# A change to a kernel

A Trainium2 kernel in raw Bass. Each change is traced through the code before it is run; then its result is given, and at the end why.

## The inputs

From the reference program:

~~~python
D_MODEL = 1024
BATCH = 1
SEQ = 256
DEPTH = 2
N_MIXERS = 2
N_HGRN_LAYERS = (DEPTH + 1) // 2
N_DSA_LAYERS = DEPTH // 2
HGRN_EXPAND = 128
HGRN_HEADS = D_MODEL // HGRN_EXPAND
HGRN_DK = HGRN_EXPAND
HGRN_DV = D_MODEL // HGRN_HEADS
HGRN_CHUNK = 32
ATT_HEADS = 16
ATT_HEAD_DIM = D_MODEL // ATT_HEADS
ATT_KV_HEADS = 2
ATT_GROUP = ATT_HEADS // ATT_KV_HEADS
IDX_HEADS = 8
IDX_HEAD_DIM = 64
TOPK_MAX = 256
Q_BLOCK = 128
DSA_SPLITS = (ATT_HEADS * ATT_HEAD_DIM, ATT_KV_HEADS * ATT_HEAD_DIM, ATT_KV_HEADS * ATT_HEAD_DIM,
              IDX_HEADS * IDX_HEAD_DIM, IDX_HEAD_DIM, IDX_HEADS)
DSA_IN_WIDTH = sum(DSA_SPLITS)
REL_BUCKETS = 32
REL_MAX_DIST = 128
D_FF = 2816
CONV_WIDTH = 3
EPS = 1e-6
NEG_BIG = -1e30
TINY = 1e-30
N_A_LAYERS = DEPTH // 2
N_B_LAYERS = DEPTH - N_A_LAYERS
CHUNK = 128
GMLP_HALF = 2 * D_MODEL
GMLP_GROUPS = 16
GMLP_GROUP_DIM = GMLP_HALF // GMLP_GROUPS
N_HEADS = 8
QK_NOPE = 128
QK_ROPE = 64
V_DIM = 128
KV_RANK = 256
Q_RANK = 512
def setup_inputs(seed=0):
    out = dict(first_inputs(seed))
    for name, value in second_inputs(seed + 1).items():
        if name != "x":
            out[name + "_2"] = value
    return out
def setup_inputs(seed=0):
    import zlib
    import numpy as np
    out = dict(_drawn_inputs(seed))
    spreads = {}
    factors = {'ffn_conv_b': 2.789,
     'ffn_post_g_2': 3.678,
     'mix_pre_g_2': 2.957,
     'gmlp_ln_g_2': 6.76,
     'gmlp_ln_b_2': 6.932,
     'gmlp_b_s_2': 4.459,
     'kv_norm_g_2': 4.174,
     'kv_a_norm_g_2': 4.549,
     'mla_q_norm_g_2': 8.0}
    for name, (base, spread) in spreads.items():
        noise = np.random.default_rng([zlib.crc32(name.encode()), seed]).standard_normal(out[name].shape)
        drawn = base * np.exp(spread * noise) if base else spread * noise
        out[name] = __import__('jax').numpy.asarray(drawn.astype(out[name].dtype))
    for name, factor in factors.items():
        out[name] = (out[name] * factor).astype(out[name].dtype)
    return out
~~~

## The kernel

This version passes the check below. Parts that the changes do not touch are left out, as marked.

~~~python
from contextlib import ExitStack
import numpy as np
import concourse.bass as bass
from concourse import mybir
ALU = mybir.AluOpType
ACT = mybir.ActivationFunctionType
F32 = mybir.dt.float32
F32R = mybir.dt.float32r
I32 = mybir.dt.int32
AX_X = mybir.AxisListType.X
P = 128
L = 256
TB = L // P
D = 1024
KT = D // P
FF = 2816
NF = FF // P
RING = 6
# ... lines 19 to 30 left out
G2 = 16
# ... lines 32 to 36 left out
VROW = {}
# ... lines 38 to 43 left out
CC = {}
# ... lines 45 to 76 left out
def two_blocks_kernel(nc, T, out):
# ... lines 78 to 141 left out
    with ExitStack() as ctx:
        def sb(name, shape, dt=F32):
            return ctx.enter_context(nc.sbuf_tensor(name, shape, dt))
# ... lines 145 to 149 left out
        x_hi = sb("x_hi", [P, KT, L], F32R)
        x_lo = sb("x_lo", [P, KT, L], F32R)
        h_hi = sb("h_hi", [P, 2, L], F32R)
        h_lo = sb("h_lo", [P, 2, L], F32R)
        H = sb("H", [P, TB, D])
        SQ = sb("SQ", [P, KT, L])
        gs = sb("gs", [P, 2, L])
        sl = sb("sl", [P, 2, L])
# ... lines 158 to 161 left out
        R = sb("R", [P, L])
        R2 = sb("R2", [P, L])
        RT = sb("RT", [P, L])
# ... lines 165 to 170 stand in the diff
        f_r = sb("f_r", [P, 2])
        r_tok = sb("r_tok", [P, 2])
# ... lines 173 to 176 left out
        eps6 = sb("eps6", [P, 1])
# ... lines 178 to 183 left out
        ps = ctx.enter_context(nc.psum_tensor("ps", [P, 8, 512], F32))
# ... lines 185 to 223 left out
        U, V2 = cut(0, G2, L), cut(4 * K1, 2, 2048)
        WS, WST = cut(8 * K1, G2, P), cut(10 * K1, G2, P)
# ... lines 226 to 230 left out
        kr = cut(4 * K1, L)
        cA = cut(4 * K1 + 256, 4, L)
# ... lines 233 to 235 left out
        c_ident = col(cst, CC["ident"], P)
# ... lines 237 to 241 left out
        vcol = lambda name, j: vec[:, VROW[name] + j:VROW[name] + j + 1]
        sq_flat = SQ[:, :, :].rearrange("p a b -> p (a b)")
        gain_rows = {"mid": cut(10 * K1, D), "p2": cut(11 * K1, D), "gp": cut(12 * K1, D), "p3": cut(10 * K1, D),
                     "p4": cut(11 * K1, D), "mp": cut(10 * K1, D), "p5": cut(11 * K1, D)}
        landed = [sem(f"landed{n}") for n in range(RING)]
        hi_done = sem("hi_done")
        lo_done = sem("lo_done")
        used = sem("used")
# ... lines 250 to 253 left out
        def S(name):
            if name not in sems:
                sems[name] = sem(name)
            return sems[name]
# ... lines 258 to 263 left out
        X_TILES = [("hg", 8), ("ffn0", 8), ("ds", 8), ("ffn1", 8), ("ffn2", 8), ("gm", 8), ("ffn3", 8), ("kv", 8), ("kc", 2),
                   ("ffn4", 8), ("ml", 8), ("mq", 4), ("ffn5", 8)]
        INNER = [("kc", 2), ("mq", 4)]
        TURNS = ["hg", "ffn0", "ds", "ffn1", "ffn2", "gm", "ffn3", "kv", "ml", "ffn5"]
        ROWS = TURNS[1:] + ["out"]
        POST = ["p2", "gp", "p3", "p4", "mp", "p5"]
        GAINS_IN = {"mid": 32, "p2": 32, "gp": 48, "p3": 80, "p4": 80, "mp": 112, "p5": 112}
# ... lines 271 to 276 stand in the diff
        def inner(what, n, v):
            i = [m for m, _ in INNER].index(n)
            return S(what), (sum(k for _, k in INNER[:i]) if what == "sq_act" else i) + v
        def once(what, n, per=1, v=1):
            return S(what), per * TURNS.index(n) + v
        def rows_of(n, v):
            return S("h_rows"), 4 * ROWS.index(n) + v
        def tile(what, f, v):
            return S(what), v + NF * (f - 2 if what == "plain_gs" else f)
# ... lines 286 to 289 left out
        def load(sp, c, srcs, n=0, c0=None):
            c0 = c if c0 is None else c0
            s = c0 % RING
            if c0 >= RING:
                sp.wait_ge(lo_done, c - RING + 1)
# ... lines 295 to 298 left out
        def split_hi(act, c0, n=0):
# ... lines 300 to 303 left out
            if c0 >= RING:
                act.wait_ge(used, c0 - RING + 1 + RING * n)
            nc.scalar.activation(w_hi[:, s, :], raw[:, s, :], ACT.Copy).then_inc(hi_done, 1)
        def split_lo(dve, c0, n=0):
# ... lines 308 to 310 left out
            dve.wait_ge(hi_done, c0 + 1 + RING * n)
            nc.vector.tensor_tensor(w_lo[:, s, :], raw[:, s, :], w_hi[:, s, :].bitcast(F32), ALU.subtract)\
                .then_inc(lo_done, 1)
# ... lines 314 to 319 left out
        def feat_tile(pe, o, c0, m0=0, K=KT, n=0, x_wait=None, xk=0):
            s = c0 % RING
            whi, wlo = wv(s, K)
            for k in range(K):
                if x_wait is not None:
                    pe.wait_ge(*x_tiles("x_lo_done", x_wait, k + 1))
# ... lines 326 to 336 stand in the diff
            return last
        ENDS = ["hgrn", "ffn0", "dsa", "ffn1", "ffn2", "gmlp", "ffn3", "ffn4", "mla", "ffn5"]
        ORDER = {n: BY_HALF if n in ("hgrn", "ffn0") else BY_ROWS for n in ENDS}
        def out_rows(pe, c0, hi, lo, first, last, name, part=(0, 1, 2, 3)):
            s = c0 % RING
            for i in part:
                tb, hf = ORDER[name][i]
                t = slice(tb * P, tb * P + P)
                f = slice(hf * 512, hf * 512 + 512)
                mm = mm3(pe, ps[:, 4 + 2 * tb + hf, :], hi[:, t], lo[:, t], w_hi[:, s, f], w_lo[:, s, f], first, last)
                if last and i < 3:
                    mm.then_inc(S("acc_bank"), 1)
            return mm
# ... lines 350 to 353 left out
                engine.wait_ge(used, start[name] + size[name])
# ... lines 355 to 387 stand in the diff
            nc.vector.reciprocal(r_tok[:, :], rt[:, :]).then_inc(S("row_r"), 1)
            dve.wait_ge(*once("row_r", n))
# ... lines 390 to 396 stand in the diff
                mm = pe.matmul(ps[:, R_BANK[n], tb * P:tb * P + P], ones[:, 0:P], diag[:, tb, :], start=True, stop=True)
            mm.then_inc(S("spread"), 1)
        def dve_spread(dve, n):
            dve.wait_ge(*once("spread", n))
            nc.vector.tensor_copy(R[:, :], ps[:, R_BANK[n], 0:L]).then_inc(S("r_done"), 1)
# ... lines 402 to 407 left out
        def act_root(act, n, src, width):
            act.wait_ge(*inner("sum_done", n, 1))
            nc.scalar.activation(RT[:, :], src, ACT.Sqrt, bias=eps6[:, 0:1], scale=1.0 / width).then_inc(S("root_done"), 1)
# ... lines 411 to 414 left out
        def act_post(act, n, name, factor=1.0):
# ... lines 416 to 423 stand in the diff
                    nc.scalar.activation(f_rt[:, tb:tb + 1], f_sq[:, tb, 1:2], ACT.Sqrt, bias=f_b[:, tb:tb + 1],
                                         scale=1.0 / (D * factor ** 2)).then_inc(S("f_rt"), 1)
        def dve_post(dve, n, name, factor=1.0):
            p = POST.index(n)
# ... lines 428 to 442 stand in the diff
                for hf in range(2):
                    f = slice(hf * 512, hf * 512 + 512)
                    nc.vector.scalar_tensor_tensor(H[:, tb, f], sq_flat[:, tb * D + hf * 512:tb * D + hf * 512 + 512],
                                                   f_r[:, tb:tb + 1], H[:, tb, f], ALU.mult, ALU.add).then_inc(S("h_rows"), 1)
        FN = [f"ffn{f}" for f in range(6)]
        def tile_chunk(c0, i0):
# ... lines 449 to 471 left out
        def ffn_pe(pe, f):
            c0 = start[FN[f]]
            n_ = FN[f]
            conv = f < 2
            gate_read, up_read = ("gate_read", "up_read") if conv else ("plain_gs", "hid")
            def up_part(i, n, i0):
                par = i0 % 2
                c = tile_chunk(c0, i0)
                for what, read in enumerate((gate_read, up_read)):
                    pe.wait_ge(lo_done, c + what + 1 + RING * n)
                    if i0 >= 2:
                        pe.wait_ge(*tile(read, f, i - 1))
# ... lines 484 to 495 stand in the diff
            if f != 4:
                pe_spread(pe, n_)
            up_part(1, 0, 1)
            up_part(2, 0, 2)
            if f != 4:
                pe.wait_ge(*once("r_done", n_))
            down_part(0, 0, 0, c0 + 6)
            with pe.Fori(1, 10) as n:
                for i0 in (3, 4):
                    up_part(2 * n + i0 - 2, n - 1, i0)
# ... lines 506 to 513 stand in the diff
        def ffn_act(act, f):
            c0 = start[FN[f]]
            n_ = FN[f]
            conv = f < 2
            def high(i, par):
                act.wait_ge(*tile("hid", f, i + 1))
                nc.scalar.activation(h_hi[:, par, :], hid[:, par, :], ACT.Copy).then_inc(S("hid_hi"), 1)
            def it(i, n, i0):
                par = i0 % 2
# ... lines 523 to 532 left out
                act.wait_ge(*tile("conv_gs" if conv else "plain_gs", f, i + 1))
# ... lines 534 to 536 left out
                if conv:
                    act.wait_ge(*tile("up_read", f, i + 1))
                    nc.scalar.activation(ua[:, :], us[:, :], ACT.Identity, scale=conv_col(2, f, NF + i),
                                         bias=conv_col("b", f, NF + i)).then_inc(S("up_tap"), 1)
# ... lines 541 to 544 left out
            if f != 4:
                act_roots(act, n_)
            for i in range(3):
                it(i, 0, i)
            with act.Fori(1, 10) as n:
# ... lines 550 to 555 stand in the diff
                split_hi(act, c0 + c + HI_AHEAD)
        def low(dve, f, i, par):
            dve.wait_ge(*tile("hid_hi", f, i))
            nc.vector.tensor_tensor(h_lo[:, par, :], hid[:, par, :], h_hi[:, par, :].bitcast(F32), ALU.subtract)\
                .then_inc(S("hid_lo"), 1)
        def conv_dve(dve, f):
            c0 = start[FN[f]]
            def own(k, i, ins=None):
                if ins is not None:
                    ins.then_inc(S("conv_step"), 1)
                else:
                    dve.wait_ge(S("conv_step"), 3 * i + k + 3 * NF * f)
# ... lines 568 to 576 left out
            def product(i, par):
                own(0, i)
                dve.wait_ge(*tile("silu", f, i))
                nc.vector.tensor_tensor(hid[:, par, :], sl[:, par, :], ua[:, :], ALU.mult).then_inc(S("hid"), 1)
            def it(i, n, i0):
                par = i0 % 2
# ... lines 583 to 585 left out
                nc.vector.tensor_tensor(gs[:, par, :], ps[:, 2 * par, 0:L], R[:, :], ALU.mult).then_inc(S("gate_read"), 1)
# ... lines 587 to 593 left out
                if i0 > 0:
                    product(i, 1 - par)
                own(1, i)
                tap(gs[:, par, :], ga, 2, i).then_inc(S("conv_gs"), 1)
                split_lo(dve, c + 1 + AHEAD, n)
                if i0 > 0:
# ... lines 600 to 606 stand in the diff
            with dve.Fori(1, 10) as n:
                it(2 * n + 1, n - 1, 3)
                it(2 * n + 2, n - 1, 4)
            it(21, 0, 21)
            up_first(NF)
            up_second(NF)
            product(NF, 1)
        def plain_dve(dve, f):
            c0 = start[FN[f]]
            def it(i, n, i0):
                par = i0 % 2
# ... lines 618 to 621 left out
                nc.vector.tensor_tensor(gs[:, par, :], ps[:, 2 * par, 0:L], R[:, :], ALU.mult).then_inc(S("plain_gs"), 1)
                split_lo(dve, c + 1 + AHEAD, n)
                dve.wait_ge(*tile("silu", f, i + 1))
                nc.vector.tensor_tensor(ga[:, :], sl[:, par, :], R[:, :], ALU.mult).then_inc(S("plain_step"), 1)
# ... lines 626 to 629 left out
                dve.wait_ge(S("plain_step"), i + 1 + NF * (f - 2))
                dve.wait_ge(used, gate_at + 1)
                nc.vector.tensor_tensor(hid[:, par, :], ps[:, 2 * par + 1, 0:L], ga[:, :], ALU.mult).then_inc(S("hid"), 1)
# ... lines 633 to 638 left out
        def ffn_dve(dve, f):
            if f != 4:
                dve_roots(dve, FN[f])
                dve_spread(dve, FN[f])
# ... lines 643 to 649 stand in the diff
        oss = sb("oss", [P, 4, 4])
        flat = lambda v: v.rearrange("p a l -> p (a l)")
# ... lines 652 to 659 left out
        def hgrn_pe(pe):
# ... lines 661 to 663 left out
            pe.transpose(ps[:, 0, 0:16], vst[0:16, 0, :], c_ident[0:16, 0:16]).then_inc(S("vec_ps"), 1)
            pe_turn(pe, "hg")
            for t in range(16):
                pe.wait_ge(lo_done, c0 + t + 1)
# ... lines 668 to 671 left out
                feat_tile(pe, ps[:, t % 4, 0:L], c0 + t, x_wait="hg" if t == 0 else None).then_inc(used, 1)
# ... lines 673 to 716 left out
            def value_rows(k):
                c = c0 + 16 + k
                pe.wait_ge(lo_done, c + 1)
# ... lines 720 to 726 stand in the diff
                if t < 2:
                    pe.wait_ge(S("hg_pd"), 7 + t)
                else:
                    pe.wait_ge(S("hg_g"), t - 1)
                feat_tile(pe, ps[:, (3, 0)[t % 2], 0:L], c).then_inc(used, 1)
# ... lines 732 to 753 left out
            def project(j):
                pe.wait_ge(S("hg_oxlo"), j // 2 + 1)
                pe.wait_ge(lo_done, c0 + 33 + j)
                out_rows(pe, c0 + 32 + j, x_hi[:, j, :], x_lo[:, j, :], j == 0, j == KT - 1, "hgrn").then_inc(used, 1)
# ... lines 758 to 777 left out
        def hgrn_act(act):
# ... lines 779 to 850 left out
            def roots(hg):
                for tb in range(TB):
                    act.wait_ge(S("hg_o"), 2 * hg + tb + 1)
                    for i in range(4):
                        x = nc.scalar.activation(SQ[:, 4 * tb + i, 0:P], ps[:, 4 + 2 * hg + tb, i * P:i * P + P], ACT.Square,
                                                 accum_out=oss[:, 2 * hg + tb, i:i + 1])
# ... lines 857 to 908 left out
        def hgrn_dve(dve):
# ... lines 910 to 927 left out
            def widen(n, g):
# ... lines 929 to 934 left out
                Q, K = blocks(Qd), blocks(kk)
# ... lines 936 to 997 left out
            for t in range(8):
                split_lo(dve, c0 + 24 + t + AHEAD)
                dve.wait_ge(used, c0 + 24 + t + 1)
                nc.vector.tensor_tensor(Gh[:, t, :], ps[:, (3, 0)[t % 2], 0:L], R[:, :], ALU.mult).then_inc(S("hg_g"), 1)
# ... lines 1002 to 1019 left out
        def dve_residual(dve, name, h_sem):
            for i, (tb, hf) in enumerate(ORDER[name]):
                acc_complete(dve, name, i)
                f = slice(hf * 512, hf * 512 + 512)
# ... lines 1024 to 1029 stand in the diff
                    if g >= 2:
                        pe.wait_ge(S("at_lsb"), DSA_COUNT["lsb"] + g - 1)
                    logits(g, ps[:, g % 2, 0:ATT_W]).then_inc(S("at_lps"), 1)
                g = h - 2
                if 0 <= g < NH:
# ... lines 1035 to 1037 left out
                    for m in range(3):
                        mm = pe.transpose(ps[:, 2, m * P:m * P + P], pr[:, g % 4, m * P:m * P + P], c_ident)
                    mm.then_inc(S("at_tps"), 1)
                g = h - 5
                if 0 <= g < NH and g % per == per - 1:
# ... lines 1043 to 1050 stand in the diff
                    t = g // per
                    if g % per == 0 and t >= 1:
# ... lines 1053 to 1057 left out
                    pe.matmul(o[:, 0:P], v(0), pT[:, g % 2, 0:P], start=True, stop=True)
                    pe.matmul(o[:, P:L], v(0), pT[:, g % 2, P:L], start=True, stop=False)
# ... lines 1060 to 1065 stand in the diff
                if 0 <= g < NH and g % per == per - 1:
                    t = g // per
# ... lines 1068 to 1070 left out
                    nc.scalar.activation(oS[:, t % 2, :], ps[:, 3, 0:L], ACT.Copy).then_inc(S(f"{n}_osb"), 1)
                if h < NH:
# ... lines 1073 to 1076 left out
                    nc.scalar.activation(pr[:, h % 4, 0:P], lg[:, h % 2, 0:P], ACT.Exp, bias=s_[:, 0:1], scale=-1.0,
                                         accum_out=s_[:, 2:3]).then_inc(S("at_exp"), 1)
                    nc.scalar.activation(pr[:, h % 4, P:ATT_W], lg[:, h % 2, P:ATT_W], ACT.Exp, bias=s_[:, 1:2], scale=-1.0,
                                         accum_out=s_[:, 3:4]).then_inc(S("at_exp"), 1)
                g = h - 2
                if 0 <= g < NH:
                    act.wait_ge(S("at_tps"), DSA_COUNT["tps"] + g + 1)
                    nc.scalar.activation(pT[:, g % 2, :], ps[:, 2, 0:ATT_W], ACT.Copy).then_inc(S("at_pt"), 1)
                g = h - 4
                if 0 <= g < NH and g % per == per - 1:
                    t = g // per
                    act.wait_ge(S(f"{n}_osb"), t + 1)
                    nc.scalar.activation(x_hi[:, t, :], oS[:, t % 2, :], ACT.Copy).then_inc(S("at_xhi"), 1)
# ... lines 1090 to 1383 left out
        def mid_dve(dve):
            dve_residual(dve, "ffn1", S("h4"))
            dve.wait_ge(S("h4"), 4)
            dve.wait_ge(S("in_gain"), GAINS_IN["mid"])
# ... lines 1388 to 1394 left out
        def gmlp_pe(pe):
            c0 = start["gmlp"]
            pe_turn(pe, "gm")
            for hf in range(2):
                if hf:
                    pe.wait_ge(S("gm_wst"), 4)
                for k in range(KT):
                    c = c0 + 8 * hf + k
# ... lines 1403 to 1414 stand in the diff
            pe_spread(pe, "gm")
# ... lines 1416 to 1427 stand in the diff
                        pe.wait_ge(S("gm_ln"), 2 * (g // 4) + 2)
                    if g >= 4:
                        pe.wait_ge(S("gm_sv"), g - 3)
                    for tb in range(TB):
                        mm = pe.matmul(ps[:, g % 4, tb * P:tb * P + P], V2[:, tb, g * P:g * P + P], WST[:, g, :],
                                       start=True, stop=True)
                    mm.then_inc(S("gm_sp"), 1)
                if g >= LAG:
# ... lines 1436 to 1442 stand in the diff
            act_roots(act, "gm")
            def values(hf):
# ... lines 1445 to 1458 stand in the diff
            values(0)
            for k in range(1, KT):
                split_hi(act, c0 + 8 + k + HI_AHEAD)
            values(1)
            for t in range(16):
                split_hi(act, c0 + 16 + t + HI_AHEAD)
                act.wait_ge(S("gm_us"), t + 1)
                nc.scalar.activation(U[:, t, :], gs[:, t % 2, :], ACT.Gelu_apprx_tanh).then_inc(S("gm_u"), 1)
# ... lines 1467 to 1473 left out
                if t == 3:
                    act.wait_ge(S("gm_var"), 2)
                    for tb in range(TB):
                        nc.scalar.activation(lnst[:, tb, 3:4], lnst[:, tb, 2:3], ACT.Sqrt, bias=eps5[:, 0:1], scale=1.0 / 2048)\
                            .then_inc(S("gm_std"), 1)
            for g in range(G2):
# ... lines 1480 to 1486 stand in the diff
            nc.vector.tensor_tensor(WS, WS, c_tri.unsqueeze(1).broadcast_to([P, G2, P]), ALU.mult).then_inc(S("gm_ws"), 1)
            dve_roots(dve, "gm")
            for k in range(16):
                split_lo(dve, c0 + k + AHEAD)
            dve_spread(dve, "gm")
            def means():
                dve.wait_ge(S("gm_v"), 8)
# ... lines 1494 to 1548 left out
        def act_inner(act, n, K, width, gain, free, squares):
            for j in range(K):
                act.wait_ge(S(f"{n}_c"), j + 1)
                nc.scalar.activation(squares[:, j, :], cA[:, j, :], ACT.Square).then_inc(S("sq_act"), 1)
            act.wait_ge(used, free)
            for j in range(K):
                nc.scalar.activation(x_hi[:, j, :], cA[:, j, :], ACT.Copy, scale=vcol(gain, j)).then_inc(S("x_hi_done"), 1)
# ... lines 1556 to 1571 left out
        def kv_pe(pe):
            c0 = start["kv"]
# ... lines 1574 to 1580 stand in the diff
            pe_sum(pe, "kc", ps[:, 7, 0:L], 2, gs)
            pe_rope(pe, "kv", 0, kr, 3)
            for h in range(NH_M):
                c = c0 + 3 + h // 4
                if h % 4 == 0:
                    pe.wait_ge(lo_done, c + 1)
# ... lines 1587 to 1590 left out
                mm = feat_tile(pe, ps[:, h % 4, 0:L], c, m0=(h % 4) * P, K=2, x_wait="kc" if h == 0 else None)
# ... lines 1592 to 1599 left out
            for n in range(2):
                c = c0 + 5 + n
                pe.wait_ge(lo_done, c + 1)
# ... lines 1603 to 1609 left out
        def kv_act(act):
            c0 = start["kv"]
            act_turned(act, "kv", lambda j: ("kv_norm_g_2", j), c0)
# ... lines 1613 to 1619 stand in the diff
            act_inner(act, "kc", 2, 256, "kv_a_norm_g_2", c0 + 3, gs)
            for n in range(2):
# ... lines 1622 to 1629 left out
        def kv_dve(dve):
            c0 = start["kv"]
            dve_roots(dve, "kv")
            dve_spread(dve, "kv")
# ... lines 1634 to 1640 stand in the diff
            dve_rope(dve, "kv", 0, kr, 3)
            for h in range(NH_M):
# ... lines 1643 to 1650 left out
        def mla_pe(pe):
            c0 = start["mla"]
            pe_turn(pe, "ml")
            for t in range(4):
                pe.wait_ge(lo_done, c0 + t + 1)
                feat_tile(pe, ps[:, t, 0:L], c0 + t, x_wait="ml" if t == 0 else None).then_inc(used, 1)
                if t == 1:
                    pe_spread(pe, "ml")
            pe.wait_ge(*once("r_done", "ml"))
            pe_sum(pe, "mq", ps[:, 7, 0:L], 4, SQ)
            for t in range(12):
                c = c0 + 4 + t // 2
                if t % 2 == 0:
                    pe.wait_ge(lo_done, c + 1)
                if t >= 4:
                    pe.wait_ge(S("ml_q"), t - 3)
                mm = feat_tile(pe, ps[:, t % 4, 0:L], c, m0=(t % 2) * P, K=4, x_wait="mq" if t == 0 else None)
# ... lines 1668 to 1678 left out
        def mla_act(act):
            c0 = start["mla"]
            act_turned(act, "ml", lambda j: ("mix_pre_g_2", 8 + j), c0)
            act_roots(act, "ml")
            for t in range(4):
                split_hi(act, c0 + t + HI_AHEAD)
            act_inner(act, "mq", 4, 512, "mla_q_norm_g_2", c0 + 4, SQ)
# ... lines 1686 to 1692 stand in the diff
            dve_spread(dve, "ml")
            for t in range(4):
                split_lo(dve, c0 + t + AHEAD)
                dve.wait_ge(used, c0 + t + 1)
                nc.vector.tensor_tensor(cA[:, t, :], ps[:, t, 0:L], R[:, :], ALU.mult).then_inc(S("mq_c"), 1)
# ... lines 1698 to 1752 left out
        def _(pool):
# ... lines 1754 to 1774 left out
            def gain(n, src):
                pool.dma_start(gain_rows[n], src.broadcast_to([P, D])).then_inc(S("in_gain"), 16)
            pool.wait_ge(*rows_of("ffn1", 4))
            gain("mid", T["final_norm"].rearrange("(a d) -> a d", a=1))
            gain("p2", T["ffn_post_g_2"][0, 0:1])
            pool.wait_ge(*rows_of("ffn2", 4))
            pool.dma_start(WS, T["gmlp_w_s_2"][0].rearrange("g t c -> t g c")).then_inc(S("in_ws"), 16)
# ... lines 1782 to 1788 left out
            pool.wait_ge(*rows_of("ffn3", 4))
            gain("p3", T["ffn_post_g_2"][0, 1:2])
            gain("p4", T["ffn_post_g_2"][1, 0:1])
            pool.wait_ge(*rows_of("kv", 4))
            gain("mp", T["mix_post_g_2"][1:2, :])
            pool.wait_ge(*rows_of("ml", 4))
            gain("p5", T["ffn_post_g_2"][1, 1:2])
        @block.scalar
        def _(act):
            hgrn_act(act)
            act_turned(act, "ffn0", lambda j: ("ffn_norm", j), start["ffn0"])
            ffn_act(act, 0)
            dsa_act(act)
# ... lines 1802 to 1820 stand in the diff
            act_post(act, "p5", "ffn5", 0.5)
# ... lines 1822 to 1887 left out
~~~

## The check

Each version is built for the chip and then run in the instruction-level simulator with its race detector on. The run must end, and the outputs must be finite and agree with the reference within bounds. A version can fail by a data race, a semaphore race, a deadlock, NaN or inf, wrong values, a read of memory that it has not written, or a refusal by the build. The simulator fills memory that was never written with NaN and refuses most reads of bytes that still belong to an earlier tile.

## Change 1, to the kernel above

~~~diff
--- before.py
+++ after.py
@@ -165,6 +165,7 @@
         diag = sb("diag", [P, TB, P])
         ss = sb("ss", [P, 2])
         rt = sb("rt", [P, 2])
+        warm = sb("warm", [P, 1])
         f_sq = sb("f_sq", [P, 2, 2])
         f_b = sb("f_b", [P, 2])
         f_rt = sb("f_rt", [P, 2])
@@ -271,6 +272,7 @@
         BY_HALF = [(0, 0), (1, 0), (0, 1), (1, 1)]
         BY_ROWS = [(0, 0), (0, 1), (1, 0), (1, 1)]
         TURN_BANK = (4, 6, 5, 7)
+        NORMED = ["ffn2", "gm", "ffn3", "kv", "ml", "ffn5"]
         def x_tiles(what, n, v):
             names = [m for m, _ in X_TILES]
             return S(what), sum(k for _, k in X_TILES[:names.index(n)]) + v
@@ -326,11 +328,12 @@
                 last = mm3(pe, o, whi[:, k, m0:m0 + P], wlo[:, k, m0:m0 + P], x_hi[:, xk + k, :], x_lo[:, xk + k, :],
                            k == 0, k == K - 1)
             return last
+        V_BANKS = ((0, 1, 6, 7), (2, 3, 4, 5))
         def tok_rows(pe, banks, c0, k, K):
             s = c0 % RING
             for tb in range(TB):
                 for hf in range(2):
-                    o = ps[:, banks + 2 * tb + hf, :]
+                    o = ps[:, banks[2 * tb + hf], :]
                     f = slice(hf * 512, hf * 512 + 512)
                     t = slice(tb * P, tb * P + P)
                     last = mm3(pe, o, x_hi[:, k, t], x_lo[:, k, t], w_hi[:, s, f], w_lo[:, s, f], k == 0, k == K - 1)
@@ -355,33 +358,49 @@
         def pe_turn(pe, n):
             if n == "hg":
                 pe.wait_ge(S("in_x"), 16)
+            early = n in NORMED
+            if early:
+                pe.wait_ge(*rows_of(n, 2))
+                for k in range(KT):
+                    turn_block(pe, n, k, 0)
             for q in range(4):
                 if n != "hg":
                     pe.wait_ge(*rows_of(n, 4 if q > 1 else 2 if n in ("ffn0", "ds") else 3))
                 for k in (2 * q, 2 * q + 1):
-                    for tb in range(TB):
-                        mm = pe.transpose(ps[:, TURN_BANK[q], (k % 2) * L + tb * P:(k % 2) * L + tb * P + P],
-                                          H[:, tb, k * P:k * P + P], c_ident)
+                    for tb in range(1 if early else 0, TB):
+                        mm = turn_block(pe, n, k, tb)
                 mm.then_inc(S("turned"), 1)
+        def turn_block(pe, n, k, tb):
+            return pe.transpose(turn_bank(n, k // 2)[:, (k % 2) * L + tb * P:(k % 2) * L + tb * P + P],
+                                H[:, tb, k * P:k * P + P], c_ident)
+        def turn_bank(n, q):
+            return ps[:, 2 + q if n in NORMED else TURN_BANK[q], :]
         def act_turned(act, n, gain, free):
             if free:
                 act.wait_ge(used, free)
             for q in range(4):
                 act.wait_ge(*once("turned", n, 4, q + 1))
                 for k in (2 * q, 2 * q + 1):
-                    nc.scalar.activation(x_hi[:, k, :], ps[:, TURN_BANK[q], (k % 2) * L:(k % 2) * L + L], ACT.Copy,
+                    nc.scalar.activation(x_hi[:, k, :], turn_bank(n, q)[:, (k % 2) * L:(k % 2) * L + L], ACT.Copy,
                                          scale=vcol(*gain(k))).then_inc(S("x_hi_done"), 1)
+        def row_square(act, tb):
+            nc.scalar.activation(sq_flat[:, tb * D:tb * D + D], H[:, tb, :], ACT.Square, accum_out=ss[:, tb:tb + 1])\
+                .then_inc(S("row_sq"), 1)
+        def early_square(act, n):
+            act.wait_ge(*rows_of(n, 2))
+            row_square(act, 0)
+        def root_table(act):
+            nc.scalar.activation(warm[:, :], eps6[:, :], ACT.Sqrt)
         def act_roots(act, n):
-            for tb in range(TB):
-                nc.scalar.activation(sq_flat[:, tb * D:tb * D + D], H[:, tb, :], ACT.Square, accum_out=ss[:, tb:tb + 1])\
-                    .then_inc(S("row_sq"), 1)
+            for tb in range(1 if n in NORMED else 0, TB):
+                row_square(act, tb)
             act.wait_ge(*once("row_sq", n, 2, 2))
             nc.scalar.activation(rt[:, :], ss[:, :], ACT.Sqrt, bias=eps6[:, 0:1], scale=1.0 / D).then_inc(S("row_root"), 1)
         def dve_turned(dve, n, gain):
             for q in range(4):
                 dve.wait_ge(*x_tiles("x_hi_done", n, 2 * q + 2))
                 for k in (2 * q, 2 * q + 1):
-                    nc.vector.scalar_tensor_tensor(x_lo[:, k, :], ps[:, TURN_BANK[q], (k % 2) * L:(k % 2) * L + L], vcol(*gain(k)),
+                    nc.vector.scalar_tensor_tensor(x_lo[:, k, :], turn_bank(n, q)[:, (k % 2) * L:(k % 2) * L + L], vcol(*gain(k)),
                                                    x_hi[:, k, :].bitcast(F32), ALU.mult, ALU.subtract).then_inc(S("x_lo_done"), 1)
         def dve_roots(dve, n):
             dve.wait_ge(*once("row_root", n))
@@ -390,7 +409,8 @@
             for tb in range(TB):
                 d = nc.vector.tensor_scalar(diag[:, tb, :], c_ident, r_tok[:, tb:tb + 1], None, ALU.mult)
             d.then_inc(S("diag_done"), 1)
-        R_BANK = {n: {"gm": 0, "kv": 3}.get(n, 7) for n in TURNS}
+        R_BANK = {n: {"gm": 0}.get(n, 7) for n in TURNS}
+        KV_BANK = (0, 1, 6)
         def pe_spread(pe, n):
             pe.wait_ge(*once("diag_done", n))
             for tb in range(TB):
@@ -416,8 +436,8 @@
             p = POST.index(n)
             for i, (tb, hf) in enumerate(BY_ROWS):
                 acc_complete(act, name, i)
-                nc.scalar.activation(sq_flat[:, tb * D + hf * 512:tb * D + hf * 512 + 512], ps[:, 4 + 2 * tb + hf, :], ACT.Square, accum_out=f_sq[:, tb, hf:hf + 1])\
-                    .then_inc(S("f_sq"), 1)
+                nc.scalar.activation((gs, sl)[hf].rearrange("p a l -> p (a l)"), ps[:, 4 + 2 * tb + hf, :], ACT.Square,
+                                     accum_out=f_sq[:, tb, hf:hf + 1]).then_inc(S("f_sq"), 1)
                 if hf:
                     act.wait_ge(S("f_sq"), 4 * p + i + 1)
                     act.wait_ge(S("f_b"), 2 * p + tb + 1)
@@ -428,15 +448,15 @@
             g = gain_rows[n]
             for tb in range(TB):
                 for hf in range(2):
+                    if not hf and not tb:
+                        dve.wait_ge(S("in_gain"), GAINS_IN[n])
                     dve.wait_ge(S("f_sq"), 4 * p + 2 * tb + hf + 1)
+                    f = slice(hf * 512, hf * 512 + 512)
+                    nc.vector.tensor_tensor(sq_flat[:, tb * D + hf * 512:tb * D + hf * 512 + 512], ps[:, 4 + 2 * tb + hf, :], g[:, f],
+                                            ALU.mult).then_inc(S("f_gain"), 1)
                     if not hf:
                         nc.vector.tensor_scalar(f_b[:, tb:tb + 1], f_sq[:, tb, 0:1], 1.0 / (D * factor ** 2), 1e-6 / factor ** 2,
                                                 ALU.mult, ALU.add).then_inc(S("f_b"), 1)
-                    if not hf and not tb:
-                        dve.wait_ge(S("in_gain"), GAINS_IN[n])
-                    f = slice(hf * 512, hf * 512 + 512)
-                    nc.vector.tensor_tensor(sq_flat[:, tb * D + hf * 512:tb * D + hf * 512 + 512], ps[:, 4 + 2 * tb + hf, :], g[:, f],
-                                            ALU.mult).then_inc(S("f_gain"), 1)
                 dve.wait_ge(S("f_rt"), 2 * p + tb + 1)
                 linked(dve, nc.vector.reciprocal(f_r[:, tb:tb + 1], f_rt[:, tb:tb + 1]))
                 dve.wait_ge(S("f_gain"), 4 * p + 2 * tb + 2)
@@ -484,12 +504,14 @@
                     mm = feat_tile(pe, ps[:, 2 * par + what, 0:L], c + what,
                                    x_wait=n_ if i0 == 0 and what == 0 else None)
                     mm.then_inc(used, 1)
-            def down_part(i, n, i0, c):
-                pe.wait_ge(lo_done, c + 1 + RING * n)
-                pe.wait_ge(*tile("hid_lo", f, i + 1))
+            def down_part(i, n, i0, c, part=(0, 1, 2, 3)):
+                if 0 in part:
+                    pe.wait_ge(lo_done, c + 1 + RING * n)
+                    pe.wait_ge(*tile("hid_lo", f, i + 1))
                 par = i0 % 2
-                mm = out_rows(pe, c, h_hi[:, par, :], h_lo[:, par, :], i0 == 0, i0 == NF - 1, n_)
-                mm.then_inc(used, 1)
+                mm = out_rows(pe, c, h_hi[:, par, :], h_lo[:, par, :], i0 == 0, i0 == NF - 1, n_, part)
+                if 3 in part:
+                    mm.then_inc(used, 1)
             if f != 4:
                 pe_turn(pe, n_)
             up_part(0, 0, 0)
@@ -506,8 +528,13 @@
                     down_part(2 * n + i0 - 4, n - 1, i0 - 2, tile_chunk(c0, i0) + 2)
             up_part(21, 0, 21)
             down_part(19, 0, 19, c0 + 63)
-            down_part(20, 0, 20, c0 + 64)
-            down_part(21, 0, 21, c0 + 65)
+            if conv:
+                down_part(20, 0, 20, c0 + 64)
+                down_part(21, 0, 21, c0 + 65)
+            else:
+                for tb in range(TB):
+                    down_part(20, 0, 20, c0 + 64, (2 * tb, 2 * tb + 1))
+                    down_part(21, 0, 21, c0 + 65, (2 * tb, 2 * tb + 1))
         def conv_col(name, f, tile):
             return vec[:, bass.ds(VROW["ffn_conv_w" if name != "b" else "ffn_conv_b"]
                                   + (f * 132 + name * 44 if name != "b" else f * 44) + tile, 1)]
@@ -550,6 +577,7 @@
                 it(2 * n + 1, n - 1, 3)
                 it(2 * n + 2, n - 1, 4)
             it(21, 0, 21)
+            root_table(act)
             act.wait_ge(used, c0 + 64)
             high(21, 1)
             for c in (64, 65):
@@ -600,7 +628,7 @@
                     low(dve, f, i, 1 - par)
                 dve.wait_ge(used, gate_at + 1)
                 nc.vector.tensor_tensor(us[:, :], ps[:, 2 * par + 1, 0:L], R[:, :], ALU.mult).then_inc(S("up_read"), 1)
-                if i0 > 1:
+                if 1 < i0 < NF - 1:
                     split_lo(dve, c + 2 + AHEAD, n)
             for i in range(3):
                 it(i, 0, i)
@@ -643,7 +671,7 @@
             (conv_dve if f < 2 else plain_dve)(dve, f)
             dve.wait_ge(used, start[FN[f]] + 64)
             low(dve, f, NF, 1)
-            for c in (64, 65):
+            for c in (63, 64, 65) if f < 2 else (64, 65):
                 split_lo(dve, start[FN[f]] + c + AHEAD)
         vst = cut(10 * K1, VSTAGES, P)
         lbt = sb("lbt", [P, 4, KT])
@@ -720,7 +748,7 @@
                 if k == 0:
                     pe.wait_ge(S("vec_own"), 1)
                     pe.wait_ge(*once("r_done", "hg"))
-                tok_rows(pe, 4, c, k, KT).then_inc(used, 1)
+                tok_rows(pe, (4, 5, 6, 7), c, k, KT).then_inc(used, 1)
             def gate_tile(t):
                 c = c0 + 24 + t
                 pe.wait_ge(lo_done, c + 1)
@@ -1024,6 +1052,8 @@
                 nc.vector.tensor_tensor(H[:, tb, f], H[:, tb, f], ps[:, 4 + 2 * tb + hf, :], ALU.add).then_inc(h_sem, 1)
         DSA_COUNT = {"lps": 8, "lsb": 16, "mn": 16, "exp": 32, "tps": 16, "pt": 16, "ops": 8, "xhi": 8, "xlo": 8}
         def att_pe(pe, n, NH, per, c_out, logits, value):
+            def out_part(t, part=(0, 1, 2, 3)):
+                return out_rows(pe, c_out + t, x_hi[:, t, :], x_lo[:, t, :], t == 0, t == KT - 1, "mla", part)
             for h in range(-1, NH + 5):
                 g = h + 1
                 if g < NH:
@@ -1043,8 +1073,10 @@
                     t = g // per
                     pe.wait_ge(lo_done, c_out + t + 1)
                     pe.wait_ge(S("at_xlo"), DSA_COUNT["xlo"] + t + 1)
-                    out_rows(pe, c_out + t, x_hi[:, t, :], x_lo[:, t, :], t == 0, t == KT - 1, {"da": "dsa", "ma": "mla"}[n])\
-                        .then_inc(used, 1)
+                    if t < KT - 2:
+                        out_part(t).then_inc(used, 1)
+                    else:
+                        out_part(t, (0, 1))
                 g = h - 3
                 if 0 <= g < NH:
                     pe.wait_ge(S("at_pt"), DSA_COUNT["pt"] + g + 1)
@@ -1060,6 +1092,8 @@
                     mm = pe.matmul(o[:, P:L], v(1), pT[:, g % 2, L:L + P], start=False, stop=True)
                     if g % per == per - 1:
                         mm.then_inc(S("at_ops"), 1)
+            out_part(KT - 2, (2, 3)).then_inc(used, 1)
+            out_part(KT - 1, (2, 3)).then_inc(used, 1)
         def att_act(act, n, NH, per, c_out):
             for h in range(NH + 5):
                 g = h - 4
@@ -1403,12 +1437,12 @@
                     pe.wait_ge(lo_done, c + 1)
                     if not hf:
                         pe.wait_ge(*x_tiles("x_lo_done", "gm", k + 1))
-                    tok_rows(pe, 4 * hf, c, k, KT).then_inc(used, 1)
+                    tok_rows(pe, V_BANKS[hf], c, k, KT).then_inc(used, 1)
                     if c == c0 + 5:
                         pe.wait_ge(*x_tiles("x_lo_done", "gm", KT))
                         pe.wait_ge(S("gm_ws"), 1)
                         for g in range(G2):
-                            mm = pe.transpose(ps[:, 4 + g // 4, (g % 4) * P:(g % 4) * P + P], WS[:, g, :], c_ident)
+                            mm = pe.transpose(ps[:, V_BANKS[1][g // 4], (g % 4) * P:(g % 4) * P + P], WS[:, g, :], c_ident)
                             if g % 4 == 3:
                                 mm.then_inc(S("gm_wps"), 1)
             pe.wait_ge(S("gm_v"), 4)
@@ -1416,12 +1450,16 @@
             pe.wait_ge(*once("r_done", "gm"))
             for t in range(16):
                 pe.wait_ge(lo_done, c0 + 17 + t)
+                if t in (2, 3):
+                    pe.wait_ge(S("gm_v"), t + 3)
                 if t >= 4:
                     pe.wait_ge(S("gm_us"), t - 3)
                 feat_tile(pe, ps[:, t % 4, 0:L], c0 + 16 + t).then_inc(used, 1)
             pe.wait_ge(S("gm_us"), 16)
             pe.wait_ge(S("gm_v"), 8)
             LAG = 2
+            def out_part(k, part=(0, 1, 2, 3)):
+                return out_rows(pe, c0 + 32 + k, x_hi[:, k % KT, :], x_lo[:, k % KT, :], k == 0, k == G2 - 1, "gmlp", part)
             for g in range(G2 + LAG):
                 if g < G2:
                     if g % 4 == 0:
@@ -1436,7 +1474,12 @@
                     k = g - LAG
                     pe.wait_ge(lo_done, c0 + 33 + k)
                     pe.wait_ge(S("gm_glo"), k + 1)
-                    out_rows(pe, c0 + 32 + k, x_hi[:, k % KT, :], x_lo[:, k % KT, :], k == 0, k == G2 - 1, "gmlp").then_inc(used, 1)
+                    if k < G2 - 2:
+                        out_part(k).then_inc(used, 1)
+                    else:
+                        out_part(k, (0, 1))
+            out_part(G2 - 2, (2, 3)).then_inc(used, 1)
+            out_part(G2 - 1, (2, 3)).then_inc(used, 1)
         def gmlp_act(act):
             c0 = start["gmlp"]
             act_turned(act, "gm", lambda j: ("mix_pre_g_2", j), c0)
@@ -1445,14 +1488,14 @@
                 act.wait_ge(used, c0 + 8 + 8 * hf)
                 for tb in range(TB):
                     for q in range(2):
-                        nc.scalar.activation(V2[:, tb, hf * D + q * 512:hf * D + q * 512 + 512], ps[:, 4 * hf + 2 * tb + q, :],
+                        nc.scalar.activation(V2[:, tb, hf * D + q * 512:hf * D + q * 512 + 512], ps[:, V_BANKS[hf][2 * tb + q], :],
                                              ACT.Gelu_apprx_tanh, scale=r_tok[:, tb:tb + 1],
                                              accum_out=lnsum[:, tb, 2 * hf + q:2 * hf + q + 1]).then_inc(S("gm_v"), 1)
             for k in range(KT):
                 split_hi(act, c0 + k + HI_AHEAD)
             for b in range(4):
                 act.wait_ge(S("gm_wps"), b + 1)
-                nc.scalar.activation(WST[:, 4 * b:4 * b + 4, :].rearrange("p a b -> p (a b)"), ps[:, 4 + b, :], ACT.Copy)\
+                nc.scalar.activation(WST[:, 4 * b:4 * b + 4, :].rearrange("p a b -> p (a b)"), ps[:, V_BANKS[1][b], :], ACT.Copy)\
                     .then_inc(S("gm_wst"), 1)
             act.wait_ge(*once("row_r", "gm"))
             split_hi(act, c0 + 8 + HI_AHEAD)
@@ -1480,7 +1523,9 @@
                 split_hi(act, c0 + 32 + g + HI_AHEAD)
                 act.wait_ge(S("gm_g"), g + 1)
                 nc.scalar.activation(x_hi[:, g % KT, :], hid[:, g % 2, :], ACT.Copy).then_inc(S("gm_ghi"), 1)
+            root_table(act)
             act_post(act, "gp", "gmlp")
+            early_square(act, "ffn3")
         def gmlp_dve(dve):
             c0 = start["gmlp"]
             dve.wait_ge(S("in_ws"), 16)
@@ -1574,7 +1619,7 @@
             pe_turn(pe, "kv")
             for t in range(3):
                 pe.wait_ge(lo_done, c0 + t + 1)
-                feat_tile(pe, ps[:, t, 0:L], c0 + t, x_wait="kv" if t == 0 else None).then_inc(used, 1)
+                feat_tile(pe, ps[:, KV_BANK[t], 0:L], c0 + t, x_wait="kv" if t == 0 else None).then_inc(used, 1)
                 if t == 1:
                     pe_spread(pe, "kv")
             pe.wait_ge(S("kept"), 4)
@@ -1613,7 +1658,7 @@
             act_roots(act, "kv")
             for q in range(4):
                 act.wait_ge(*x_tiles("x_lo_done", "kv", 2 * q + 2))
-                nc.scalar.activation(SQ[:, 2 * q:2 * q + 2, :].rearrange("p a l -> p (a l)"), ps[:, TURN_BANK[q], :], ACT.Copy)\
+                nc.scalar.activation(SQ[:, 2 * q:2 * q + 2, :].rearrange("p a l -> p (a l)"), turn_bank("kv", q), ACT.Copy)\
                     .then_inc(S("kept"), 1)
             for t in range(3):
                 split_hi(act, c0 + t + HI_AHEAD)
@@ -1634,7 +1679,7 @@
             for t in range(3):
                 split_lo(dve, c0 + t + AHEAD)
                 dve.wait_ge(used, c0 + t + 1)
-                x = nc.vector.tensor_tensor(cA[:, t, :] if t < 2 else kr, ps[:, t, 0:L], R[:, :], ALU.mult)
+                x = nc.vector.tensor_tensor(cA[:, t, :] if t < 2 else kr, ps[:, KV_BANK[t], 0:L], R[:, :], ALU.mult)
                 x.then_inc(S("kc_c") if t < 2 else S("kv_rin"), 1)
             dve.wait_ge(S("kv_rin"), 1)
             dve_inner(dve, "kc", 2, "kv_a_norm_g_2")
@@ -1686,7 +1731,9 @@
             for n in range(6):
                 split_hi(act, c0 + 4 + n + HI_AHEAD)
             att_act(act, "ma", NH_M, 1, c0 + 10)
+            root_table(act)
             act_post(act, "mp", "mla")
+            early_square(act, "ffn5")
         def mla_dve(dve):
             c0 = start["mla"]
             dve_roots(dve, "ml")
@@ -1802,19 +1849,23 @@
             act_turned(act, "ffn1", lambda j: ("ffn_norm", 8 + j), start["ffn1"])
             ffn_act(act, 1)
             mid_act(act)
+            early_square(act, "ffn2")
             act_turned(act, "ffn2", lambda j: ("ffn_pre_g_2", j), start["ffn2"])
             ffn_act(act, 2)
             act_post(act, "p2", "ffn2", 0.5)
+            early_square(act, "gm")
             gmlp_act(act)
             act_turned(act, "ffn3", lambda j: ("ffn_pre_g_2", 8 + j), start["ffn3"])
             ffn_act(act, 3)
             act_post(act, "p3", "ffn3", 0.5)
+            early_square(act, "kv")
             kv_act(act)
             act.wait_ge(used, start["ffn4"])
             for k in range(KT):
                 nc.scalar.activation(x_hi[:, k, :], SQ[:, k, :], ACT.Copy, scale=vcol("ffn_pre_g_2", 16 + k)).then_inc(S("x_hi_done"), 1)
             ffn_act(act, 4)
             act_post(act, "p4", "ffn4", 0.5)
+            early_square(act, "ml")
             mla_act(act)
             act_turned(act, "ffn5", lambda j: ("ffn_pre_g_2", 24 + j), start["ffn5"])
             ffn_act(act, 5)
~~~

### Trace

1. Hunks in order.
- `warm` [P,1] is added; `NORMED` lists six turns.
- `tok_rows` takes a bank tuple; `V_BANKS` = (0,1,6,7), (2,3,4,5).
- `pe_turn` transposes row block 0 early after `rows_of(n, 2)`. NORMED turns use banks 2 to 5.
- `act_roots` is split: `early_square` does tb 0. `root_table` writes `warm`.
- `R_BANK["kv"]` goes from 3 to 7; `KV_BANK` = (0,1,6).
- `act_post` writes its squares to `gs`/`sl` instead of SQ; `dve_post` moves the gain product and gain wait ahead of `f_b`.
- `down_part` gets parts; plain FFNs order tiles 20 and 21 by rows.
- The conv `split_lo` of chunk 63+AHEAD moves after `low`.
- hgrn passes banks (4,5,6,7).
- `att_pe` and gmlp split their last two output chunks by rows.
- gmlp gets waits on `gm_v` at t = 2, 3. kv reads its new banks. `early_square` calls are placed in ACT's stream.

2. Early turn. Is block 0 of H complete at `rows_of(n, 2)`? `dve_post` increments `h_rows` in the order (0,0), (0,1), (1,0), (1,1), so 2 means both halves of tb 0. For "ffn2" it is 4*3+2 = 14. The writes in `mid_dve` are left out; the old wait of 3 for q = 0, 1 agrees with row order but does not prove it. Banks 4 and 5 hold the tb 0 accumulators. DVE's last read of them precedes the H update that counts 2, and ACT's read precedes it through `f_sq`. Banks 2 and 3 held FFN up tiles, attention or gmlp tiles, all consumed before the final output matmuls could run. The early writes close.

3. Late part. q = 0, 1 wait 3 rows and q = 2, 3 wait 4, then write tb 1 and increment `turned`. ACT reads bank 2+q only after `turned` q+1, while PE has moved to the next bank. Transposes overwrite, so two visits to one bank do not disturb each other's data; the Trainium skill's PSUM page says `first_mm` clears bits, not data.

4. Next users of banks 2 to 5. FFN `up_part(0)` uses banks 0, 1 and walks `x_lo_done` to k+1 = 8, so `up_part(1)` into banks 2, 3 comes after every DVE read, and ACT's reads precede through `x_hi_done`. The spread in bank 7 follows four rows; the down parts into 4 to 7 follow `r_done`. For "ml", tiles t = 2, 3 in banks 2, 3 follow t = 0, which waits for all eight x tiles. These close.

5. gmlp. hf 0 writes banks 0, 1, 6, 7 while the turn in 2 to 5 is still being read: disjoint. The WS transposes into 2 to 5 wait `x_lo_done` KT. hf 1 reuses them after `gm_wst` 4. The spread into bank 0 waits `gm_v` 4. Tile t = 2 waits 5 and t = 3 waits 6; `values(1)` reads bank 2 as its fifth and bank 3 as its sixth, so the counts match. Banks 4, 5 are covered by `gm_v` 8 before out rows. ACT's read loop uses the same tuple.

6. kv. t = 0, 1, 2 go to 0, 1, 6; the spread to 7. Does `pe_sum` in bank 7 meet DVE's copy out of 7? The sum needs squares, which need `kc_c`, incremented by a DVE multiply that follows the copy on DVE's queue and consumes R. The inner lines of `pe_sum` and line 402 on are left out, but that dependency chain is printed for its input. `pe_rope` in bank 3 and heads in 0 to 3 follow `kept` 4.

7. Squares. `row_sq` still counts 2 per turn: one from `early_square`, one from `act_roots`, and the latter waits 2*index+2. tb 0 of SQ is overwritten after `h_rows` 2, when DVE has consumed that row's product. For kv the `kept` writes come after the `row_sq` wait.

8. `gs` and `sl` in `act_post`. Each is 2*256 = 512 floats, the width of one bank. ACT writes each twice, separated by `act.wait_ge(S("f_sq"), 4 * p + i + 1)` at i = 1. Could DVE still read `sl` for tile 21? `acc_complete` follows PE's last tile, which needs `hid_lo` 22, after DVE's `ga` product. Later DVE writes of `gs` follow its `f_sq` waits. DVE's product in SQ no longer depends on an ACT write there; its two inputs are one PSUM and one SBUF operand, which the Vector engine can take.

9. Plain FFN tail. Order: 20 banks 4, 5; 21 banks 4, 5; 20 banks 6, 7 plus `used`; 21 banks 6, 7 plus `used`. `lo_done` and `hid_lo` are waited at the first part. Does tile 21 need tile 20's `used`? ACT `high(21, 1)` and DVE `low` wait only c0+64, given by tile 19, and both precede the splits of 64 and 65. `acc_bank` increments at i = 0, 1, 2 in the old order. No cycle.

10. Conv tail. The removed call was chunk 63+AHEAD; it is now first in (63, 64, 65), so `lo_done` keeps its order. DVE reaches it after `used` c0+64, which needs `lo_done` c0+64; tile 21 has already split chunk 62+AHEAD, enough for any AHEAD of at least 1.

11. gmlp output tail. `used` for k = 14 is now incremented after k = 15's first part, which waits `gm_glo` 16, hence ACT's copy for g = 15. Before that copy ACT runs `split_hi(act, c0 + 32 + g + HI_AHEAD)`, waiting `used` >= c0+47+HI_AHEAD-5. With HI_AHEAD = 4 that is c0+46, met by k = 13. With 5 it is c0+47, which needs k = 14 and would close a cycle. The value of HI_AHEAD is left out. LAG = 2 fits 4: at ACT's g the wait is then for k = g-2, while 5 would force k = g-1 and undo the lag. That is an inference, not a proof.

12. Attention tail. The same delayed `used` applies to c_out+6. The splits in `att_act` and DVE's loop are left out; at HI_AHEAD 4 a split beside t = 7 needs c_out+6, already given by t = 5. The hard-coded "mla" only selects `ORDER`, BY_ROWS for both names. x_hi tiles 6, 7 stay until `act_turned` waits `used` at `start["ffn5"]`.

13. `warm`. ACT writes it from `eps6`, already an ACT bias; nothing reads it, and ACT's self waits on `f_sq` or `row_sq` separate its writes. It adds four bytes of data per partition.

14. Weighing. Banks, counters and buffer reuse close on printed lines. The riskiest new access is the early transpose into banks 4 and 5, closed by `pe.wait_ge(*rows_of(n, 2))`. The remaining risk is a deadlock in step 11 if the hidden lookahead is 5. A pass is the likelier forecast.

Verdict before the run: it passes the check (chance of passing: 66 in 100).

### Result

The version passed the check.

## Why change 1 passed

A near version failed with a data race:

~~~text
PsumBankConflict: PSUM bank conflict (core 0): PE WRITE(ps) and the earlier Activation READ(ps) both use PSUM bank 6, partitions 0-31, and nothing orders them: the earlier instruction is Activation instruction #699 and engine PE is only synchronized with Activation instructions through #698.
Prior Instruction I-2093 : ACT Activation wait:S[acc_bank]>=15 out=[dt.float32@gs_set:[[512, 128], [1, 512]], dt.float32@f_sq_set+2:[[4, 128], [1, 1]]] in=[dt.float32@ps_set+3072:[[4096, 128], [1, 512]], 0, 1, 0] func=ActivationFunctionType.Square  update:S[f_sq]++1
[cut]
~~~

From that version to this one (the hunks that bear on the fault; 10 others are left out):

~~~diff
--- before.py
+++ after.py
@@ -362,5 +363,5 @@
                 pe.wait_ge(*rows_of(n, 2))
                 for k in range(KT):
-                    turn_block(pe, k, 0)
+                    turn_block(pe, n, k, 0)
             for q in range(4):
                 if n != "hg":
@@ -368,9 +369,11 @@
                 for k in (2 * q, 2 * q + 1):
                     for tb in range(1 if early else 0, TB):
-                        mm = turn_block(pe, k, tb)
+                        mm = turn_block(pe, n, k, tb)
                 mm.then_inc(S("turned"), 1)
-        def turn_block(pe, k, tb):
-            return pe.transpose(ps[:, TURN_BANK[k // 2], (k % 2) * L + tb * P:(k % 2) * L + tb * P + P],
+        def turn_block(pe, n, k, tb):
+            return pe.transpose(turn_bank(n, k // 2)[:, (k % 2) * L + tb * P:(k % 2) * L + tb * P + P],
                                 H[:, tb, k * P:k * P + P], c_ident)
+        def turn_bank(n, q):
+            return ps[:, 2 + q if n in NORMED else TURN_BANK[q], :]
         def act_turned(act, n, gain, free):
             if free:
@@ -379,5 +382,5 @@
                 act.wait_ge(*once("turned", n, 4, q + 1))
                 for k in (2 * q, 2 * q + 1):
-                    nc.scalar.activation(x_hi[:, k, :], ps[:, TURN_BANK[q], (k % 2) * L:(k % 2) * L + L], ACT.Copy,
+                    nc.scalar.activation(x_hi[:, k, :], turn_bank(n, q)[:, (k % 2) * L:(k % 2) * L + L], ACT.Copy,
                                          scale=vcol(*gain(k))).then_inc(S("x_hi_done"), 1)
         def row_square(act, tb):
@@ -398,5 +401,5 @@
                 dve.wait_ge(*x_tiles("x_hi_done", n, 2 * q + 2))
                 for k in (2 * q, 2 * q + 1):
-                    nc.vector.scalar_tensor_tensor(x_lo[:, k, :], ps[:, TURN_BANK[q], (k % 2) * L:(k % 2) * L + L], vcol(*gain(k)),
+                    nc.vector.scalar_tensor_tensor(x_lo[:, k, :], turn_bank(n, q)[:, (k % 2) * L:(k % 2) * L + L], vcol(*gain(k)),
                                                    x_hi[:, k, :].bitcast(F32), ALU.mult, ALU.subtract).then_inc(S("x_lo_done"), 1)
         def dve_roots(dve, n):
~~~

The easiest place to break is the early half of `pe_turn`. After `pe.wait_ge(*rows_of(n, 2))` PE transposes all eight blocks of tb 0 while tb 1 is still being finished, so ACT and DVE may still be reading the tb 1 accumulators in banks 6 and 7.

The line that keeps it right is `return ps[:, 2 + q if n in NORMED else TURN_BANK[q], :]`. It places an early turn in banks 2 to 5. Banks 4 and 5 held tb 0, whose readers finish before `h_rows` reaches 2. Banks 2 and 3 held tiles consumed earlier.

The near version wrote `TURN_BANK[k // 2]`, so k = 2, 3 went to bank 6 and k = 6, 7 to bank 7 under the same wait. The message shows ACT's Square at `f_sq_set+2` (tb 1, hf 0), reading `ps_set+3072` (bank 6) after `acc_bank` 15. With three increments per end, 15 is the third of "ffn2". By the order of `act_post`, #698 is the tb 0 Sqrt, which DVE awaits through `f_rt` before the H updates that bring `h_rows` to 2. PE synchronized only through #698 is therefore PE after the wait for 2 rows, and the write is the early "gm" transpose, although its own record is cut.

The deciding rule is the message's: same bank and partitions, nothing ordering them. The Trainium skill's PSUM page agrees, reporting a hardware collision error for a TensorE write against a ScalarE read in one bank and quadrant. No chip run is shown.

The trace in hindsight. The forecast was right. Step 2 decided it: it ties banks 4 and 5 to the readers that finish before `h_rows` 2, and banks 2 and 3 to consumed tiles. It did not spell out that 6 and 7 are the banks still busy, which the near run's message shows for bank 6.

Steps 11 and 12 rested on the left-out HI_AHEAD. The recount holds: at g = 15 the wait is c0 + 42 + HI_AHEAD, so 4 needs c0+46, given by k = 13, and 5 needs c0+47. The pass settles that no such cycle exists, but does not print the value. Steps 2 and 6 also leaned partly on left-out lines of `mid_dve` and `pe_sum`.

To carry over. When PE work is moved ahead to a half-complete row count, list which PSUM banks the unfinished half still occupies and check that every bank the early writes touch has had its last reader before that count.
